# A change to a kernel

A Trainium2 kernel in raw Bass. Each change is traced through the code before it is run; then its result is given, and at the end why.

## The inputs

From the reference program:

~~~python
D_MODEL = 1024
BATCH = 1
SEQ = 256
DEPTH = 2
HEAD_DIM = 64
N_HEADS_SB = 8
N_HEADS_MOBA = 8
W_SB = N_HEADS_SB * HEAD_DIM
W_MOBA = N_HEADS_MOBA * HEAD_DIM
N_BRANCH = 2
IN_COLS = 3 * W_SB + 3 * W_MOBA + N_BRANCH * D_MODEL
SB_Q_BLOCK = 128
MOBA_BLOCK = 256
MOBA_TOPK = 3
MOBA_Q_CHUNK = 16
REL_BUCKETS = 32
REL_MAX_DIST = 128
D_FF = 3584
N_EXPERTS = 8
TOP_K = 2
D_FF_EXPERT = 3584
N_DENSE = (DEPTH + 1) // 2
N_MOE = DEPTH // 2
N_MOD = 6
EPS = 1e-6
NEG_INF = -1e30
kernel_name = 'hybrid_stickbreak_moba_moe_block'
_drawn_inputs = setup_inputs
def setup_inputs(seed: int = 0) -> dict:
    key = jax.random.key(seed)
    ks = jax.random.split(key, 20)
    f32 = jnp.float32
    def w(k, shape, fan_in, mult=1.0):
        return jax.random.normal(k, shape, f32) * (mult * fan_in ** -0.5)
    def gain(k, shape):
        return 1.0 + 0.05 * jax.random.normal(k, shape, f32)
    return {
        'x': jax.random.normal(ks[0], (BATCH, SEQ, D_MODEL), f32),
        'c': jax.random.normal(ks[1], (BATCH, D_MODEL), f32),
        'w_mod': w(ks[2], (DEPTH, D_MODEL, N_MOD * D_MODEL), D_MODEL, 0.5),
        'b_mod': 0.01 * jax.random.normal(ks[3], (DEPTH, N_MOD * D_MODEL), f32),
        'g_mix_pre': gain(ks[4], (DEPTH, D_MODEL)),
        'g_mix_post': gain(ks[5], (DEPTH, D_MODEL)),
        'g_ffn_pre': gain(ks[6], (DEPTH, D_MODEL)),
        'g_ffn_post': gain(ks[7], (DEPTH, D_MODEL)),
        'w_in': w(ks[8], (DEPTH, D_MODEL, IN_COLS), D_MODEL),
        'w_proj_sb': w(ks[9], (DEPTH, W_SB, D_MODEL), W_SB),
        'w_proj_moba': w(ks[10], (DEPTH, W_MOBA, D_MODEL), W_MOBA),
        'w_out': w(ks[11], (DEPTH, D_MODEL, D_MODEL), D_MODEL),
        'rel_bias': 0.5 * jax.random.normal(ks[12], (REL_BUCKETS, N_HEADS_MOBA), f32),
        'w1_dense': w(ks[13], (N_DENSE, D_MODEL, D_FF), D_MODEL),
        'w3_dense': w(ks[14], (N_DENSE, D_MODEL, D_FF), D_MODEL),
        'w2_dense': w(ks[15], (N_DENSE, D_FF, D_MODEL), D_FF),
        'w_router': w(ks[16], (N_MOE, D_MODEL, N_EXPERTS), D_MODEL),
        'w1_moe': w(ks[17], (N_MOE, N_EXPERTS, D_MODEL, D_FF_EXPERT), D_MODEL),
        'w3_moe': w(ks[18], (N_MOE, N_EXPERTS, D_MODEL, D_FF_EXPERT), D_MODEL),
        'w2_moe': w(ks[19], (N_MOE, N_EXPERTS, D_FF_EXPERT, D_MODEL), D_FF_EXPERT),
    }
def setup_inputs(seed=0):
    import zlib
    import numpy as np
    out = dict(_drawn_inputs(seed))
    spreads = {}
    factors = {}
    for name, (base, spread) in spreads.items():
        noise = np.random.default_rng([zlib.crc32(name.encode()), seed]).standard_normal(out[name].shape)
        drawn = base * np.exp(spread * noise) if base else spread * noise
        out[name] = __import__('jax').numpy.asarray(drawn.astype(out[name].dtype))
    for name, factor in factors.items():
        out[name] = (out[name] * factor).astype(out[name].dtype)
    return out
~~~

## The kernel

This version passes the check below. Parts that the changes do not touch are left out, as marked.

~~~python
from contextlib import ExitStack
import concourse.bass as bass
from concourse import mybir
F32 = mybir.dt.float32
F32R = mybir.dt.float32r
I32 = mybir.dt.int32
ALU = mybir.AluOpType
ACT = mybir.ActivationFunctionType
AX = mybir.AxisListType.X
P = 128
D = 1024
KC = D // P
S = 256
C = S // P
DH = 64
# ... lines 16 to 21 left out
E = 8
EXTRA = 3
ITEMS = E + EXTRA
# ... lines 25 to 46 left out
def _ring():
# ... lines 48 to 57 left out
    assert next(mods, None) is None
    return order
MOD_COLUMNS = _mod_columns()
RING = _ring()
RING_POS = {entry: pos for pos, entry in enumerate(RING)}
MODS_AFTER = {s: [] for s in range(MOE0)}
for _pos, (_kind, _n) in enumerate(RING):
# ... lines 65 to 71 stand in the diff
        def sem(name):
            return ctx.enter_context(nc.semaphore(name))
        raw = sb("raw", [P, RAW, UNIT])
        whi = sb("whi", [P, SPLIT, UNIT], F32R)
        wlo = sb("wlo", [P, SPLIT, UNIT], F32R)
        condb = sb("condb", [P, D])
        x_eps = sb("x", [P, C, D + 1])
        x = x_eps[:, :, 0:D]
# ... lines 80 to 83 left out
        wide = sb("wide", [P, 2 * C * D])
        gates = wide[:].rearrange("p (c n) -> p c n", c=C)
        xn = wide[:, 0:C * D].rearrange("p (c n) -> p c n", c=C)
        yacc = wide[:, C * D:2 * C * D].rearrange("p (c n) -> p c n", c=C)
# ... lines 88 to 93 left out
        merged = qk[:, 0:C * D].rearrange("p (c n) -> p c n", c=C)
# ... lines 95 to 97 left out
        rows = qk[:, 2048:3072]
# ... lines 99 to 104 left out
        yrow = gdiag
        first_rows = wide[:, C * D:2 * C * D].rearrange("p (c n) -> p c n", c=C)
        second_rows = wide[:, 0:C * D].rearrange("p (c n) -> p c n", c=C)
        bias = sb("bias", [P, HEADS, S])
        gate = sb("gate", [P, D])
# ... lines 110 to 116 left out
        iota = sb("iota", [P, P])
# ... lines 118 to 137 left out
        posI = sb("posI", [P, C, ITEMS + 1])
        wI = sb("wI", [P, C, ITEMS + 1])
        cur = sb("cur", [P, 2, C])
        ctl = sb("ctl", [P, 2 + ITEMS])
        ctli = sb("ctli", [P, 2 + ITEMS], I32)
        tokid = sb("tokid", [P, C])
        jrow = sb("jrow", [P, ITEMS])
        wpair = sb("wpair", [P, 2, C])
# ... lines 146 to 151 stand in the diff
        memR = sb("memR", [P, C, E], F32R)
        upperR = sb("upperR", [P, P], F32R)
        onesR = sb("onesR", [P, P], F32R)
        rowsM = qk[0:DEPTH * MODS, 2048:2048 + P]
# ... lines 156 to 160 left out
        bank = [ps[:, i, :] for i in range(8)]
# ... lines 162 to 267 left out
        cur_done = sem("cur_done")
        gat_done = sem("gat_done")
        gath_done = sem("gath_done")
        tokid_set = sem("tokid_set")
# ... lines 272 to 277 stand in the diff
        elo_done = sem("elo_done")
        yg_done = sem("yg_done")
        yrow_done = sem("yrow_done")
        yrow_free = sem("yrow_free")
        pair_done = sem("pair_done")
        spare_set = sem("spare_set")
# ... lines 284 to 287 left out
        zero_out = sem("zero_out")
# ... lines 289 to 296 left out
        def place(s):
            return RING_POS[("unit", s)] if s < MOE0 else s + MOD_UNITS
        def dma_value(s, r):
            return 16 * (place(s) // RAW + 1) + r * 16
        def slot(s):
            return place(s) % RAW
# ... lines 303 to 310 left out
        def wait_at_least(eng, semaphore, value):
            if not isinstance(value, int) or value > 0:
                eng.wait_ge(semaphore, value)
        def split_hi(act, s, r=0, halves=(0, 1)):
# ... lines 315 to 317 left out
            for h in halves:
                part = slice(h * D, (h + 1) * D)
                nc.scalar.activation(whi[:, home(s), part], raw[:, slot(s), part], ACT.Copy).then_inc(hi_done, 1)
        def split_lo(dve, s, r=0, halves=(0, 1)):
            if 0 in halves:
                wait_at_least(dve, unit_used, freed(s, r))
            for h in halves:
                part = slice(h * D, (h + 1) * D)
# ... lines 326 to 328 left out
        def mod_columns(dve, i, rows=(0, 1)):
            pos = RING_POS[("mod", i)]
            dve.wait_ge(raw_full[pos % RAW], 16 * (pos // RAW + 1))
            for n in rows:
                m = MOD_COLUMNS[i][n]
                tile = raw[:, pos % RAW, n * D:(n + 1) * D]
                nc.vector.scalar_tensor_tensor(tile, tile, 1.0, condb[:], ALU.mult, ALU.mult,
# ... lines 336 to 369 left out
        def _(sp):
            def load(s, r, src):
                sp.wait_ge(lo_done, splits(s, r) * 2 - (2 * RAW - 2))
                sp.dma_start(raw[:, slot(s), :], src).then_inc(raw_full[slot(s)], 16)
            sp.dma_start(gate[0:1, :], c_d).then_inc(cond_in, 16)
            for c in range(C):
                sp.dma_start(x[:, c, :], x_d[0, c * P:(c + 1) * P, :]).then_inc(x_in[c], 16)
            for pos, (kind, n) in enumerate(RING):
                if pos >= RAW:
                    was, m = RING[pos - RAW]
                    if was == "unit" and m in WHOLE:
                        sp.wait_ge(unit_used, m + 1)
                    elif was == "unit":
                        sp.wait_ge(lo_done, 2 * splits(m) + 2)
                    else:
                        sp.wait_ge(mod_done, 2 * m + 2)
                src = pre_units[n] if kind == "unit" else mod_units[n]
                if pos < 2:
                    sp.dma_start(raw[:, pos, 0:D], src[:, 0:D]).then_inc(unit0_in if pos else mod0_in, 16)
                    sp.dma_start(raw[:, pos, D:UNIT], src[:, D:UNIT]).then_inc(raw_full[pos], 16)
                else:
                    sp.dma_start(raw[:, pos % RAW, :], src).then_inc(raw_full[pos % RAW], 16)
                if pos == 7:
                    sp.wait_ge(dist_sb, 1)
                    sp.dma_start(dist_scratch[:, 0:DIST], distb[:, 0:DIST]).then_inc(dist_out, 16)
                if pos == 24:
                    sp.dma_start(wr[:], w_router[0].rearrange("(k p) e -> p k e", p=P)).then_inc(wr_in, 16)
                if pos == 11:
                    sp.wait_ge(dist_out, 16)
                    sp.dma_start(bias[:], bass.AP(dist_scratch.tensor, 0, [[1, P], [384, HEADS], [1, S]]))\
                        .then_inc(bias_in, 16)
            def load_block(item, e, b):
                for j in range(6):
                    load(BLOCK0 + 6 + j, item * FBLK + b, moe_units[e * FFN_UNITS + b * 6 + (4 + j)])
# ... lines 404 to 410 stand in the diff
                if p is not None:
                    store_rows(p)
                with sp.Fori(2, FBLK - 1) as b:
                    load_block(item, e, b)
            def load_down(item, prev, first):
                for j in range(2):
                    load(BLOCK0 + first + j, item * FBLK, moe_units[prev * FFN_UNITS + (FFN_UNITS - 2 + j)])
            def load_item(item, e, prev, p):
                for j in range(4):
                    load(BLOCK0 + j, item * FBLK, moe_units[e * FFN_UNITS + j])
                load_down(item, prev, 4)
                load_later_blocks(item, e, p)
            for j in range(4):
                load(MOE0 + j, 0, moe_units[j])
            load_later_blocks(0, 0)
            sp.wait_ge(ctl_done, 1)
            more = sp.value_load(ctli[0:1, 1:2], min_val=E - 1, max_val=ITEMS - 1)
            with sp.Fori(0, more) as p:
                prev = sp.value_load(ctli[0:1, bass.ds(p + 2, 1)], min_val=0, max_val=E - 1)
                e = sp.value_load(ctli[0:1, bass.ds(p + 3, 1)], min_val=0, max_val=E - 1)
                load_item(p + 1, e, prev, p)
            last = sp.value_load(ctli[0:1, bass.ds(more + 2, 1)], min_val=0, max_val=E - 1)
            load_down(more + 1, last, 0)
            sp.wait_ge(x_done, C * 3 + 1)
            sp.dma_start(out_d[0, 0:P, :], x[:, 0, :]).then_inc(x_out, 16)
            for half in range(2):
                cols = slice(half * NB, (half + 1) * NB)
                sp.wait_ge(x_done, C * 3 + half + 2)
                sp.dma_start(out_d[0, P:S, cols], x[:, 1, cols]).then_inc(x_out, 16)
            sp.wait_ge(x_out, 48)
        @block.scalar
        def _(act):
# ... lines 443 to 518 left out
            def router_transition():
# ... lines 520 to 537 left out
                for c in range(C):
                    act.wait_ge(xn_done, C * 3 + c + 1)
                    act.dma_start(xn_rows[c * P:(c + 1) * P, :], xn[:, c, :]).then_inc(rows_out, 16)
# ... lines 541 to 563 left out
            def mixer(l):
                base = MIX1 if l else MIX0
                def block_out(i):
# ... lines 567 to 569 left out
                    else:
                        act.wait_ge(unit_used, base + (8 if l == 0 and i == 3 else 2 * i + 2))
# ... lines 572 to 678 left out
            act.dma_start(relx[0:BUCKETS, :], rel_bias).then_inc(rel_in, 16)
            act.dma_start(onehot, onehot_d).then_inc(rel_in, 16)
# ... lines 681 to 689 left out
            nc.scalar.activation(condb[:, NB:D], bank[7], ACT.Silu).then_inc(cond_done, 1)
# ... lines 691 to 732 left out
            def tokens(item, half, pair):
                act.wait_ge(gath_done, item * 2 + (half + 1))
# ... lines 735 to 738 left out
            def expert_hi(item, half):
                ks = slice(4 * half, 4 * half + 4)
                act.wait_ge(h32e_done, item * KC + (4 * half + 4 - KC))
# ... lines 742 to 745 left out
            first_tokens(1)
            split_hi(act, MOE0 + LEAD)
            act.wait_ge(yg_done, 12)
            for half in range(2):
# ... lines 750 to 757 stand in the diff
                if p is None:
                    for j in range(4):
                        if j:
# ... lines 761 to 766 left out
                for b in range(1 if p is None else 0, FBLK):
                    s0 = BLOCK0 + 6 * b
                    for j in range(6):
# ... lines 770 to 773 left out
                        if p is None and (b, j) == (1, 2):
# ... lines 775 to 780 left out
                        if (b, j) == (1, 0) and p is not None:
                            act.wait_ge(unit_used, number(s0, r))
                            act.wait_ge(yrow_free, p * 16 + 16)
                            for half in range(2):
                                sums(p, half)
                        if b in (4, 5) and j in (2, 3):
                            act.wait_ge(elo_done, n * 2 + 2)
                            tokens(n + 1, b - 4, j - 2)
            item(0)
            act.wait_ge(ctl_done, 1)
            more = act.value_load(ctli[0:1, 1:2], min_val=E - 1, max_val=ITEMS - 1)
            with act.Fori(0, more) as p:
                item(p + 1, p)
# ... lines 794 to 798 left out
            act.wait_ge(yrow_free, more * 16 + 16)
            last_squares()
        @block.vector
        def _(dve):
            links = [0]
            def link(ins):
                links[0] += 1
                ins.then_inc(dve_link, 1)
                dve.wait_ge(dve_link, links[0])
            def normed(n, c):
                dve.wait_ge(rstd_done, C * n + c + 1)
                nc.vector.tensor_scalar(xn[:, c, :], x[:, c, :], rstd[:, c:c + 1], None, ALU.mult).then_inc(xn_done, 1)
            def first_norm():
                dve.wait_ge(cond_done, 2)
                for n, landed in enumerate((mod0_in, raw_full[0])):
                    dve.wait_ge(landed, 16)
                    m = MOD_COLUMNS[0][n]
                    tile = raw[:, 0, n * D:(n + 1) * D]
                    nc.vector.scalar_tensor_tensor(tile, tile, 1.0, condb[:], ALU.mult, ALU.mult,
# ... lines 818 to 821 left out
                for k in range(KC):
# ... lines 823 to 825 left out
                    nc.vector.scalar_tensor_tensor(A[:, k:k + 1], modT[:, SC[0] + k:SC[0] + k + 1], 1.0,
                                                   colsB[:, G_PRE[0] + k:G_PRE[0] + k + 1], ALU.add, ALU.mult)\
# ... lines 828 to 862 left out
            def hidden_b(n, c):
# ... lines 864 to 869 left out
                for k in range(4, KC):
                    nc.vector.tensor_scalar(h32[:, k, c * P:(c + 1) * P],
                                            bank[T_BANK[n][c] + 1][:, (k - 4) * P:(k - 3) * P], A[:, k:k + 1],
                                            modT[:, SH[n] + k:SH[n] + k + 1], ALU.mult, ALU.add).then_inc(h32b, 1)
# ... lines 874 to 881 left out
            def gated_y(q, i):
# ... lines 883 to 889 left out
                nc.vector.tensor_tensor(merged[:, c, cols], yacc[:, c, cols] if q == 1 else bank[Y_BANK[q][i]],
                                        gate[:, cols], ALU.mult).then_inc(yg_done, 1)
            def residual(q, c):
                dve.wait_ge(yg_done, 4 * q + 2 * c + 2)
                dve.wait_ge(ry_done, C * q + c + 1)
                nc.vector.scalar_tensor_tensor(x[:, c, :], merged[:, c, :], rstd[:, 4 + c:5 + c], x[:, c, :],
                                               ALU.mult, ALU.add).then_inc(x_done, 1)
# ... lines 897 to 956 left out
            def router_weights():
# ... lines 958 to 964 left out
                nc.vector.tensor_tensor(wrA[:], wr[:], wide(A[:]), ALU.mult).then_inc(wsum_done, 1)
            def gate_columns(q):
                dve.wait_ge(mod_done, 2 * GT_UNITS[q])
                link(nc.vector.tensor_tensor(gcol[:], modT[:, GT[q]:GT[q] + KC], colsM[:, GT[q]:GT[q] + KC], ALU.add))
                nc.vector.tensor_tensor(gcol[:], gcol[:], colsB[:, G_POST[q]:G_POST[q] + KC], ALU.mult).then_inc(gd_done, 1)
# ... lines 970 to 973 left out
            def mixer(l):
                base = MIX1 if l else MIX0
                q = 2 * l
                def after_scores(p):
# ... lines 978 to 998 left out
                    for s in range(2):
                        if p >= 4:
# ... lines 1001 to 1003 left out
                            nc.vector.tensor_scalar(eb[:, s, 0:S], eb[:, s, 0:S], rs[:, 2 * s:2 * s + 1], None,
                                                    ALU.mult).then_inc(mo_p, 1)
                            nc.vector.tensor_scalar(eb[:, s, S:384], eb[:, s, S:384], rs[:, 2 * s + 1:2 * s + 2],
                                                    None, ALU.mult).then_inc(mo_p, 1)
# ... lines 1008 to 1029 left out
                def merge_first(half):
                    for c in range(C):
                        dve.wait_ge(sig_done, 4 * l + 2 * half + 1)
                        dve.wait_ge(unit_used, base + 21 + 2 * half)
                        nc.vector.tensor_tensor(merged[:, c, half * NB:(half + 1) * NB], bank[MERGE_BANK[l][2 * half] + c][:],
                                                gates[:, c, half * NB:(half + 1) * NB], ALU.mult).then_inc(mg_evac, 1)
                def merge_second(half):
                    for c in range(C):
                        dve.wait_ge(sig_done, 4 * l + 2 * half + 2)
                        dve.wait_ge(unit_used, base + 22 + 2 * half)
# ... lines 1040 to 1130 left out
            for c in range(C):
# ... lines 1132 to 1136 left out
                nc.vector.tensor_tensor(hid[:, c, :], silu[:, c, :], bank[2 + c][:], ALU.mult).then_inc(g_done, 1)
# ... lines 1138 to 1167 left out
            def wide8(v):
                return v.broadcast_to([P, C, E])
            ids8 = ids[:].rearrange("p (a e) -> p a e", a=1).broadcast_to([P, C, E])
            dve.wait_ge(lg_done, 1)
            dve.wait_ge(rstd_done, C * 4)
            for c in range(C):
                links[0] += 1
                nc.vector.scalar_tensor_tensor(lg[:, c, :], bank[4][:, c * P:c * P + E], rstd[:, c:c + 1], off[:], ALU.mult,
# ... lines 1176 to 1193 left out
            nc.vector.scalar_tensor_tensor(posI[:, :, 0:E], bank[5][:, 0:C * E].rearrange("p (c e) -> p c e", c=C), 1.0,
                                           mem, ALU.add, ALU.mult).then_inc(cur_done, 1)
            def slots_of(src):
                for c in range(C):
                    nc.vector.tensor_scalar(gat[:, c, :], iota[:], src[:, c:c + 1], None, ALU.is_equal)\
                        .then_inc(gat_done, 1)
# ... lines 1200 to 1206 stand in the diff
                dve.wait_ge(ehi_done, item * 2 + (half + 1))
                nc.vector.tensor_tensor(hlo[:, ks, 0:P], h32e[:, ks, :], hhi[:, ks, 0:P].bitcast(F32), ALU.subtract)\
                    .then_inc(elo_done, 1)
            def first_tokens(half):
                dve.wait_ge(gath_done, half + 1)
                for k in range(4 * half + 2, 4 * half + 4):
                    nc.vector.tensor_scalar(h32e[:, k, :], bank[3 + 2 * half][:, (k % 2) * P:(k % 2 + 1) * P],
                                            A[:, k:k + 1],
                                            modT[:, SH[3] + k:SH[3] + k + 1], ALU.mult, ALU.add).then_inc(tok_dve, 1)
# ... lines 1216 to 1221 left out
            dve.wait_ge(cur_done, 1)
# ... lines 1223 to 1235 left out
            link(nc.vector.tensor_tensor(w2, ex, w1, ALU.mult))
            link(nc.vector.tensor_tensor(comb, oh1, wide8(w1), ALU.mult))
            link(nc.vector.tensor_tensor(t5, oh2, wide8(w2), ALU.mult))
# ... lines 1239 to 1241 left out
            def token_rows(step):
                work = at2[:, 1, 0, 0:5 * C * ITEMS].rearrange("p (n c i) -> p n c i", n=5, c=C)
                valid, row, low, high, junk = (work[:, i, :, :] for i in range(5))
                far = float(2 ** 16)
                place = posI[:, :, 0:ITEMS]
                if step == 0:
                    dve.wait_ge(ctl_done, 1)
                    link(nc.vector.tensor_scalar(valid, place, 1.0, None, ALU.is_ge))
# ... lines 1250 to 1257 stand in the diff
                    link(nc.vector.scalar_tensor_tensor(high, valid, far, row, ALU.mult, ALU.add))
                if step == 5:
                    link(nc.vector.tensor_reduce(rpair[:, 0, :], low, AX, ALU.min))
                if step == 6:
                    link(nc.vector.tensor_reduce(rpair[:, 1, :], high, AX, ALU.max))
                if 7 <= step < 11:
                    i, c = divmod(step - 7, C)
                    key = high if i else low
                    link(nc.vector.scalar_tensor_tensor(junk[:, c, :], key[:, c, :], rpair[:, i, c:c + 1],
                                                        wI[:, c, 1:ITEMS + 1], ALU.is_equal, ALU.mult,
# ... lines 1268 to 1271 left out
                if step == 13:
                    nc.vector.tensor_copy(ipair[:], rpair[:].rearrange("p i c -> p (i c)")).then_inc(pair_done, 1)
            def item(n, p=None):
                if p is None:
# ... lines 1276 to 1281 left out
                for b in range(1 if p is None else 0, FBLK):
                    s0 = BLOCK0 + 6 * b
                    for j in range(6):
# ... lines 1285 to 1288 left out
                        if p is None and (b, j) == (1, 2):
                            ffn_glo(1, 0, 0, *expert_hidden(0))
                        if j == 5:
                            ffn_glo(1, n * FBLK + b, 0, *expert_hidden(b))
                        split_lo(dve, s0 + j + LEAD, r)
                        if j == 3:
# ... lines 1295 to 1307 stand in the diff
            with dve.Fori(0, more) as p:
                item(p + 1, p)
            nc.vector.tensor_copy(cur[:, 0, :], posI[:, :, bass.ds(more, 1)].rearrange("p c o -> p (c o)"))\
# ... lines 1311 to 1317 stand in the diff
            for half in range(2):
                dve.wait_ge(yhi_done, half + 1)
                ks = slice(4 * half, 4 * half + 4)
                nc.vector.tensor_tensor(ylo[:, ks, :], bank[4 + half][:].rearrange("p (a n) -> p a n", a=4),
                                        yhi[:, ks, :].bitcast(F32), ALU.subtract).then_inc(ylo_done, 1)
            def last_add(c):
                for half in range(2):
                    cols = slice(half * NB, (half + 1) * NB)
                    dve.wait_ge(comb_ps, 2 * half + c + 1)
                    nc.vector.scalar_tensor_tensor(first_rows[:, c, cols], bank[(0 if c else 2) + half][:],
                                                   cur[:, 1, c:c + 1], first_rows[:, c, cols], ALU.mult, ALU.add)\
                        .then_inc(comb_add, 1)
            def last_gated(c):
                for half in range(2):
                    cols = slice(half * NB, (half + 1) * NB)
                    dve.wait_ge(comb_add, 2 * c + half + 1)
                    nc.vector.tensor_tensor(merged[:, c, cols], first_rows[:, c, cols], gate[:, cols], ALU.mult)\
# ... lines 1335 to 1345 left out
            for half in range(2):
                cols = slice(half * NB, (half + 1) * NB)
                nc.vector.scalar_tensor_tensor(x[:, 1, cols], merged[:, 1, cols], rstd[:, 5:6], x[:, 1, cols], ALU.mult,
                                               ALU.add).then_inc(x_done, 1)
        @block.gpsimd
        def _(pool):
            links = [0]
            def link(ins):
                links[0] += 1
# ... lines 1355 to 1367 stand in the diff
                links[0] += 1
            nc.gpsimd.memset(nhalf[:], -0.5).then_inc(pool_link, 1)
            links[0] += 1
            nc.gpsimd.memset(x_eps[:, :, D:D + 1], 32 * EPS ** 0.5).then_inc(eps_set, 1)
            pool.wait_ge(pool_link, links[0])
            def select(tile, op, step, channel, base, fill):
                return nc.gpsimd.affine_select(out=tile, in_=tile, compare_op=op, fill=fill, base=base,
                                               pattern=[[step, P]], channel_multiplier=channel)
# ... lines 1376 to 1422 left out
            def extra_items():
# ... lines 1424 to 1431 left out
                link(nc.gpsimd.tensor_scalar(cnt, rt[:, 11, 0, :], float(P), None, ALU.is_gt))
# ... lines 1433 to 1436 left out
                link(nc.gpsimd.tensor_scalar(ctl[:, 1:2], ctl[:, 1:2], float(E - 1), None, ALU.add))
                for i in range(EXTRA):
                    link(nc.gpsimd.tensor_scalar(sel, pre, float(i), None, ALU.is_equal))
                    link(nc.gpsimd.tensor_tensor(sel, sel, cnt, ALU.mult))
                    for c in range(C):
                        link(nc.gpsimd.tensor_tensor(a[:, c, :], pos[:, c, :], sel, ALU.mult))
                        link(nc.gpsimd.tensor_tensor(b[:, c, :], comb[:, c, :], sel, ALU.mult))
                    total(posI[:, :, E + i:E + i + 1], a)
                    link(nc.gpsimd.tensor_scalar(posI[:, :, E + i], posI[:, :, E + i], -float(P), None, ALU.add))
                    total(wI[:, :, E + 1 + i:E + 2 + i], b)
                    link(nc.gpsimd.tensor_tensor(a[:, 0, :], sel, ids[:], ALU.mult))
                    total(ctl[:, 2 + E + i:3 + E + i].rearrange("p (a b) -> p a b", a=1), a[:, 0:1, :])
                link(nc.gpsimd.tensor_copy(ctl[:, 2:2 + E], ids[:]))
                nc.gpsimd.tensor_copy(ctli[:, 1:2 + ITEMS], ctl[:, 1:2 + ITEMS]).then_inc(ctl_done, 1)
# ... lines 1451 to 1455 left out
            for i in range(4):
                nc.gpsimd.memset(wide[:, C * D + i * NB:C * D + (i + 1) * NB], 0.0).then_inc(yadd_done, 1)
# ... lines 1458 to 1460 left out
            pool.wait_ge(cnt_sb, 2)
            pool.wait_ge(mg_evac, 16)
            nc.gpsimd.memset(first_rows[:, 0, :], 0.0).then_inc(zero_set, 1)
            extra_items()
# ... lines 1465 to 1484 stand in the diff
                                             bass.IndirectOffsetOnAxis(ap=ipair[:, c:c + 1], axis=0)).then_inc(first_in, 16)
            for c in range(C):
                nc.gpsimd.indirect_dma_start(second_rows[:, c, :], None, y_rows,
                                             bass.IndirectOffsetOnAxis(ap=ipair[:, C + c:C + c + 1], axis=0))\
                    .then_inc(second_in[c], 16)
            pool.wait_ge(first_in, 16 * C)
            def weigh(c, i):
                if i:
                    pool.wait_ge(second_in[c], 16)
                side = second_rows if i else first_rows
                link(nc.gpsimd.tensor_scalar(side[:, c, :], side[:, c, :], wpair[:, i, c:c + 1], None, ALU.mult))
            def add_rows(c, quarter, s=None):
                if s is not None:
                    pool.wait_ge(unit_used, number(s, more * FBLK) + 1)
                cols = slice(quarter * S, (quarter + 1) * S)
                nc.gpsimd.tensor_tensor(first_rows[:, c, cols], first_rows[:, c, cols], second_rows[:, c, cols], ALU.add)\
# ... lines 1501 to 1514 left out
        def _(pe):
# ... lines 1516 to 1546 left out
            def rows_half(s, a_hi, a_lo, kcs, out, first, last, c, between=None):
                w_hi, w_lo = unit(s, NB)
                cs = slice(c * P, (c + 1) * P)
                for k in range(4):
                    if c == 0 and k == 2:
                        rest(s)
                    if k == 2 and between is not None:
# ... lines 1554 to 1596 left out
            def mixer(l):
                base = MIX1 if l else MIX0
# ... lines 1599 to 1653 left out
                def scores(p):
                    if p == 0:
                        pe.wait_ge(onepass, 2)
                    for s in range(2):
                        z = bank[4 + 2 * (p % 2) + s]
                        rows = slice(s * DH, (s + 1) * DH)
# ... lines 1660 to 1688 left out
                def weighted(p):
# ... lines 1690 to 1694 left out
                    for s in range(2):
                        rows = slice(s * DH, (s + 1) * DH)
# ... lines 1697 to 1930 left out
            for c in range(C):
# ... lines 1932 to 1934 left out
                for k in range(KC):
                    pe.wait_ge(h32b if k >= 4 else h32a, KC * 2 + 4 * c + 4)
                    ins = nc.tensor.matmul(bank[4][:, c * P:(c + 1) * P].rearrange("p (a e) -> p a e", e=E),
                                           h32[:, k, c * P:(c + 1) * P],
                                           wrA[:, k, :].rearrange("p (a e) -> p a e", a=1).broadcast_to([P, P // E, E]),
# ... lines 1940 to 1952 left out
            def gather(item, half):
                pe.wait_ge(gat_done, item * 2 + 2)
# ... lines 1955 to 1961 left out
                ins.then_inc(gath_done, 1)
            def rows_T(item, half):
                pe.wait_ge(rows_in, item * 16)
                for k in range(4):
# ... lines 1966 to 1973 stand in the diff
                ins.then_inc(idx_ps, 1)
            pe.wait_ge(xn_done, C * 4)
            for half in range(2):
                gather(0, half)
            def item(n, p=None):
                r = n * FBLK
                for b in range(FBLK):
                    t = n * FBLK + b
                    apart = p is None and b == 0
                    s0 = MOE0 if apart else BLOCK0 + 6 * b
                    for j in range(4 if apart else 6):
# ... lines 1985 to 1991 left out
                                pe.wait_ge(cnt_sb, 1)
                        if p is None and (b, j) == (1, 2):
                            pe.wait_ge(gate_sb, 8)
# ... lines 1995 to 2002 stand in the diff
                            pe.wait_ge(gl_done, t + base_of[1])
                            if b == 1 and p is not None:
                                pe.wait_ge(yrow_done, p * 2 + 2)
# ... lines 2006 to 2009 left out
            item(0)
            pe.wait_ge(ctl_done, 1)
            more = pe.value_load(ctli[0:1, 1:2], min_val=E - 1, max_val=ITEMS - 1)
            with pe.Fori(0, more) as p:
                item(p + 1, p)
            r = more * FBLK + FBLK
            pe.wait_ge(gl_done, r + base_of[1])
            g_hi, g_lo = expert_hidden(FBLK - 1)
            for half in range(2):
                cols = slice(half * NB, (half + 1) * NB)
                for j in range(2):
# ... lines 2021 to 2023 left out
                    w_hi, w_lo = unit(BLOCK0 + j, D)
                    for k in range(2):
                        ins = three(bank[4 + half][:], g_hi[:, 2 * j + k, :], g_lo[:, 2 * j + k, :], w_hi[:, k, cols],
# ... lines 2027 to 2033 stand in the diff
            pe.wait_ge(gatT_sb, 1)
            pe.wait_ge(h32e_done, more * KC + KC)
            for half in range(2):
# ... lines 2037 to 2058 left out
def _tiles(w, rows, cols):
    import numpy as np
    r, n = w.shape
    w = w.reshape(r // rows, rows // P, P, n // cols, cols).transpose(0, 3, 2, 1, 4)
    return np.ascontiguousarray(w.reshape(r // rows, n // cols, P, rows // P * cols))
def _mixer_units(layer, w_in, w_psb, w_pmo, w_out):
# ... lines 2065 to 2071 left out
    proj = np.stack([_tiles(w_psb, 512, NB)[0], _tiles(w_pmo, 512, NB)[0]], axis=1).reshape(-1, P, UNIT)
    return np.concatenate([first, proj, _tiles(w_out, 512, NB).reshape(-1, P, UNIT)])
def _ffn_units(w1, w3, w2):
    import numpy as np
    up1, up3, down = _tiles(w1, 512, NB), _tiles(w3, 512, NB), _tiles(w2, 256, D)[:, 0]
# ... lines 2077 to 2083 left out
def _layout(inputs):
    import numpy as np
    w_mod = inputs["w_mod"]
    columns = w_mod.transpose(0, 2, 1).reshape(DEPTH * MODS, P, D)
    mods = np.stack([np.concatenate([columns[m], columns[n]], axis=1) for m, n in MOD_COLUMNS])
# ... lines 2089 to 2097 left out
    out.update({k: inputs[k] for k in ("rel_bias", "w_router")})
    out["w_moe"] = moe
    return out
def kernel(**inputs):
# ... lines 2102 to 2106 left out
    arrays = {f"in_{name}": np.ascontiguousarray(a) for name, a in laid.items()}
    arrays["in_bucket_onehot"] = _bucket_onehot()
    args = [nc.dram_tensor(k, a.shape, mybir.dt.from_np(a.dtype), kind="ExternalInput").ap()
            for k, a in arrays.items()]
# ... lines 2111 to 2117 stand in the diff
~~~

## The check

Each version is built for the chip and then run in the instruction-level simulator with its race detector on. The run must end, and the outputs must be finite and agree with the reference within bounds. A version can fail by a data race, a semaphore race, a deadlock, NaN or inf, wrong values, a read of memory that it has not written, or a refusal by the build. The simulator fills memory that was never written with NaN and refuses most reads of bytes that still belong to an earlier tile.

## Change 1, to the kernel above

~~~diff
--- before.py
+++ after.py
@@ -65,7 +65,7 @@
     if _kind == "mod" and _pos:
         MODS_AFTER[max(n for kind, n in RING[:_pos] if kind == "unit")].append(_n)
 def build(nc, x_d, c_d, mod_units, b_mod, g_rows, pre_units,
-          rel_bias, w_router, moe_units, onehot_d, dist_scratch, xn_rows, y_rows, out_d):
+          rel_bias, w_router, moe_units, onehot_d, dist_scratch, xn_rows, y_rows, tok_rows, out_d):
     with ExitStack() as ctx:
         def sb(name, shape, dt=F32):
             return ctx.enter_context(nc.sbuf_tensor(name, shape, dt))
@@ -146,6 +146,9 @@
         rpair = sb("rpair", [P, 2, C])
         ipair = sb("ipair", [P, 2 * C], mybir.dt.uint32)
         idx = sb("idx", [P, 1], mybir.dt.uint32)
+        tokI = sb("tokI", [P, C], mybir.dt.uint32)
+        idx_all = sb("idx_all", [P, ITEMS + 1], mybir.dt.uint32)
+        tok_table = tok_rows.rearrange("(p i) o -> p (i o)", p=P)
         spare = sb("spare", [P, 1])
         top8 = sb("top8", [P, C, E])
         idx8 = sb("idx8", [P, C, E], mybir.dt.uint32)
@@ -272,6 +275,10 @@
         rows_out = sem("rows_out")
         rows_in = sem("rows_in")
         idx_ps = sem("idx_ps")
+        tok_set = sem("tok_set")
+        table_zero = sem("table_zero")
+        table_out = sem("table_out")
+        table_in = sem("table_in")
         idx_sb = sem("idx_sb")
         h32e_done = sem("h32e_done")
         ehi_done = sem("ehi_done")
@@ -404,7 +411,7 @@
             def store_rows(p):
                 sp.wait_ge(zero_out, 16)
                 sp.wait_ge(yrow_done, p * 2 + 2)
-                sp.dma_start(y_rows.rearrange("(i p) d -> i p d", p=P)[p], yrow).then_inc(yrow_free, 16)
+                sp.dma_start(y_rows.rearrange("(p i) d -> i p d", p=P)[p], yrow).then_inc(yrow_free, 16)
             def load_later_blocks(item, e, p=None):
                 for b in range(2):
                     load_block(item, e, b)
@@ -750,8 +757,10 @@
                 act.wait_ge(gps_done, 2 * 3 + half + 1)
                 nc.scalar.activation(gate[:, half * NB:(half + 1) * NB], bank[GATE_BANK[3] + half], ACT.Copy).then_inc(gate_sb, 1)
             act.wait_ge(zero_set, 1)
-            act.dma_start(y_rows[(E - 1) * P:ITEMS * P, :].rearrange("(i p) d -> p i d", p=P),
-                          first_rows[:, 0:1, :].broadcast_to([P, EXTRA + 1, D])).then_inc(zero_out, 16)
+            act.dma_start(y_rows.rearrange("(p i) d -> p i d", p=P)[:, E - 1:ITEMS + 1, :],
+                          first_rows[:, 0:1, :].broadcast_to([P, EXTRA + 2, D])).then_inc(zero_out, 16)
+            act.wait_ge(tok_set, 2)
+            act.dma_start(tok_table, idx_all[:]).then_inc(table_zero, 16)
             def sums(p, half):
                 nc.scalar.activation(yrow[:, half * NB:(half + 1) * NB], bank[4 + half], ACT.Copy).then_inc(yrow_done, 1)
             def item(n, p=None):
@@ -1200,7 +1209,7 @@
             def expert_slots(item):
                 nc.vector.tensor_copy(cur[:, 0, :], posI[:, :, bass.ds(item, 1)].rearrange("p c o -> p (c o)"))\
                     .then_inc(cur_done, 1)
-                dve.wait_ge(cur_done, item + 1)
+                dve.wait_ge(cur_done, 2)
                 slots_of(cur[:, 0, :])
             def expert_lo(item, half):
                 ks = slice(4 * half, 4 * half + 4)
@@ -1250,8 +1259,9 @@
                 if step == 1:
                     link(nc.vector.scalar_tensor_tensor(valid, place, float(P), valid, ALU.is_le, ALU.mult))
                 if step == 2:
-                    link(nc.vector.tensor_tensor(row, place, jrow[:].rearrange("p (c i) -> p c i", c=1)
-                                                 .broadcast_to([P, C, ITEMS]), ALU.add))
+                    link(nc.vector.scalar_tensor_tensor(row, place, float(ITEMS + 1),
+                                                        jrow[:].rearrange("p (c i) -> p c i", c=1)
+                                                        .broadcast_to([P, C, ITEMS]), ALU.mult, ALU.add))
                 if step == 3:
                     link(nc.vector.scalar_tensor_tensor(low, valid, -far, row, ALU.mult, ALU.add))
                 if step == 4:
@@ -1295,13 +1305,17 @@
                             ffn_g(1, n * FBLK + b, number(s0, r) + 4)
                         if p is None and b >= 3 and j < 4:
                             token_rows(4 * (b - 3) + j)
-                        if (b, j) == (2, 1):
+                        if p is None and (b, j) == (2, 1):
+                            dve.wait_ge(gath_done, 2)
+                            expert_slots(1)
+                        if (b, j) == (3, 1):
                             if p is None:
-                                dve.wait_ge(gath_done, 2)
-                            expert_slots(n + 1)
-                        if (b, j) == (3, 1):
-                            dve.wait_ge(idx_ps, n + 1)
-                            nc.vector.tensor_copy(idx[:], bank[7][:, S:S + 1]).then_inc(idx_sb, 1)
+                                dve.wait_ge(idx_ps, 1)
+                                nc.vector.tensor_copy(idx[:], bank[7][:, S:S + 1]).then_inc(idx_sb, 1)
+                            else:
+                                dve.wait_ge(table_in, 16)
+                                dve.wait_ge(gath_done, n * 2 + 2)
+                                nc.vector.tensor_copy(idx[:], idx_all[:, bass.ds(p + 2, 1)]).then_inc(idx_sb, 1)
             item(0)
             dve.wait_ge(ctl_done, 1)
             more = dve.value_load(ctli[0:1, 1:2], min_val=E - 1, max_val=ITEMS - 1)
@@ -1311,7 +1325,7 @@
                 .then_inc(cur_done, 1)
             nc.vector.tensor_copy(cur[:, 1, :], wI[:, :, bass.ds(more + 1, 1)].rearrange("p c o -> p (c o)"))\
                 .then_inc(wcur_done, 1)
-            dve.wait_ge(cur_done, more + 3)
+            dve.wait_ge(cur_done, 3)
             slots_of(cur[:, 0, :])
             dve.wait_ge(gatT_ps, 1)
             nc.vector.tensor_copy(gatT, bank[7][:, 0:S].rearrange("p (c s) -> p c s", c=C)).then_inc(gatT_sb, 1)
@@ -1355,13 +1369,15 @@
                 ins.then_inc(pool_link, 1)
                 pool.wait_ge(pool_link, links[0])
             nc.gpsimd.memset(relx, NEG).then_inc(relx_set, 1)
+            nc.gpsimd.iota(tokI[:], pattern=[[P, C]], base=0, channel_multiplier=1).then_inc(tok_set, 1)
+            nc.gpsimd.memset(idx_all[:], 0).then_inc(tok_set, 1)
             nc.gpsimd.iota(tokid[:], pattern=[[P, C]], base=0, channel_multiplier=1,
                            allow_small_or_imprecise_dtypes=True).then_inc(tokid_set, 1)
             nc.gpsimd.iota(iota[:], pattern=[[1, P]], base=1, channel_multiplier=0,
                            allow_small_or_imprecise_dtypes=True).then_inc(const, 1)
             nc.gpsimd.iota(ids[:], pattern=[[1, E]], base=0, channel_multiplier=0,
                            allow_small_or_imprecise_dtypes=True).then_inc(const, 1)
-            nc.gpsimd.iota(jrow[:], pattern=[[P, ITEMS]], base=-1, channel_multiplier=0,
+            nc.gpsimd.iota(jrow[:], pattern=[[1, ITEMS]], base=-(ITEMS + 1), channel_multiplier=0,
                            allow_small_or_imprecise_dtypes=True).then_inc(yrow_free, 16)
             for tile, value in ((ident[:], 0.0), (upper, 1.0), (lower, -1.0)):
                 nc.gpsimd.memset(tile, value).then_inc(pool_link, 1)
@@ -1465,20 +1481,29 @@
             def fetch(n):
                 pool.wait_ge(idx_sb, n + 1)
                 pool.wait_ge(gath_done, n * 2 + 2)
-                wait_at_least(pool, spare_set, n)
+                wait_at_least(pool, spare_set, 0 if isinstance(n, int) else n + 1)
                 nc.gpsimd.tensor_tensor(spare[:], tokid[:, 0:1], tokid[:, 1:2], ALU.add).then_inc(spare_set, 1)
                 nc.gpsimd.indirect_dma_start(rows, None, xn_rows, bass.IndirectOffsetOnAxis(ap=idx[:, 0:1], axis=0))\
                     .then_inc(rows_in, 16)
             pool.wait_ge(ctl_done, 1)
             pool.wait_ge(rows_out, 16 * C)
             fetch(0)
+            pool.wait_ge(pair_done, 1)
+            pool.wait_ge(table_zero, 16)
+            pool.wait_ge(spare_set, 1)
+            nc.gpsimd.tensor_tensor(spare[:], tokid[:, 0:1], tokid[:, 1:2], ALU.add).then_inc(spare_set, 1)
+            for i in range(2):
+                for c in range(C):
+                    nc.gpsimd.indirect_dma_start(tok_rows, bass.IndirectOffsetOnAxis(ap=ipair[:, i * C + c:i * C + c + 1], axis=0),
+                                                 tokI[:, c:c + 1], None).then_inc(table_out, 16)
+            pool.wait_ge(table_out, 16 * 2 * C)
+            nc.gpsimd.dma_start(idx_all[:], tok_table).then_inc(table_in, 16)
             more = pool.value_load(ctli[0:1, 1:2], min_val=E - 1, max_val=ITEMS - 1)
             with pool.Fori(0, more) as p:
                 fetch(p + 1)
-            pool.wait_ge(pair_done, 1)
             pool.wait_ge(xn_done, C * 4)
             pool.wait_ge(yrow_free, more * 16 + 16)
-            pool.wait_ge(spare_set, more + 1)
+            pool.wait_ge(spare_set, more + 2)
             nc.gpsimd.tensor_tensor(spare[:], tokid[:, 0:1], tokid[:, 1:2], ALU.add).then_inc(spare_set, 1)
             for c in range(C):
                 nc.gpsimd.indirect_dma_start(first_rows[:, c, :], None, y_rows,
@@ -1966,8 +1991,8 @@
                     kk = 4 * half + k
                     ins = nc.tensor.transpose(bank[2 + half][:, k * P:(k + 1) * P], rows[:, kk * P:(kk + 1) * P], ident[:])
                 ins.then_inc(gath_done, 1)
-            def slot_tokens(n):
-                pe.wait_ge(gat_done, n * 2 + 4)
+            def slot_tokens():
+                pe.wait_ge(gat_done, 4)
                 for c in range(C):
                     ins = nc.tensor.matmul(bank[7][:, S:S + 1], gat[:, c, :], tokid[:, c:c + 1], start=c == 0,
                                            stop=c == C - 1)
@@ -1995,8 +2020,8 @@
                             hidden_T(1, 0, 0)
                         if j < 4:
                             up(1, s0 + j, r, j % 2, j // 2)
-                        if (b, j) == (3, 0):
-                            slot_tokens(n)
+                        if p is None and (b, j) == (3, 0):
+                            slot_tokens()
                         if b in (4, 5) and j == 2:
                             rows_T(n + 1, b - 4)
                         if j == 4:
@@ -2027,7 +2052,7 @@
                                     w_lo[:, k, cols], False, j == 1 and k == 1, check=False)
                 ins.then_inc(drained, 1)
                 if half == 0:
-                    pe.wait_ge(gat_done, more * 2 + 6)
+                    pe.wait_ge(gat_done, 6)
                     for c in range(C):
                         ins = nc.tensor.transpose(bank[7][:, c * P:(c + 1) * P], gat[:, c, :], ident[:])
                     ins.then_inc(gatT_ps, 1)
@@ -2111,7 +2136,8 @@
     scratch = nc.dram_tensor("dist_scratch", (HEADS, 384), F32, kind="Internal").ap()
     out = nc.dram_tensor("out_0", (1, S, D), F32, kind="ExternalOutput").ap()
     rows = nc.dram_tensor("xn_rows", (S, D), F32, kind="Internal").ap()
-    sums = nc.dram_tensor("y_rows", (ITEMS * P, D), F32, kind="Internal").ap()
-    build(nc, *args, scratch, rows, sums, out)
+    sums = nc.dram_tensor("y_rows", ((ITEMS + 1) * P, D), F32, kind="Internal").ap()
+    tokens = nc.dram_tensor("tok_rows", ((ITEMS + 1) * P, 1), mybir.dt.uint32, kind="Internal").ap()
+    build(nc, *args, scratch, rows, sums, tokens, out)
     r = run(nc, [arrays], core_ids=[0])
     return r.results[0]["out_0"]
~~~

### Trace

1. The hunks, in order.
 - `build` gains `tok_rows`.
 - New SBUF: `tokI` [128,2], `idx_all` [128,12], both uint32. `tok_table` is a [128,12] view of the DRAM table.
 - Four semaphores: `tok_set`, `table_zero`, `table_out`, `table_in`.
 - `store_rows` stores to row q*12+i instead of i*128+q.
 - Zero fill covers i = 7..11. A second ACT DMA copies `idx_all` to `tok_table`.
 - `expert_slots` waits `cur_done` 2. `row` becomes place*12+`jrow`.
 - DVE `item`: slots only in item 0; later `idx` comes from `idx_all`. Final waits are `cur_done` 3 and `gat_done` 6.
 - Pool: new iota, memset, `jrow` pattern, `spare_set` counts, four scatters, table reload; the `pair_done` wait moves forward.
 - PE: `slot_tokens` in item 0 only.
 - Host: `y_rows` becomes 1536 rows; `tok_rows` is (1536,1).

2. Row numbering. `jrow` = i-12 and `place` is 1-based, so place 1 of item 3 gives 12+3-12 = 3, which is q=0, i=3. Place 128 of item 10 gives 1536+10-12 = 1534, within 1536. `store_rows(p)` takes index p of the i axis of "(p i) d -> i p d", so partition q goes to row 12q+p. The two agree.

3. Do the `far` keys still separate valid rows? An invalid member of an expert can have place up to 256, row about 3070. An unused extra has place -128, row about -1540. A valid `low` lies at -65536..-64001 and a valid `high` at 65536..67071, so min and max still choose valid entries, exactly in fp32. The two rows of one token differ mod 12, so `is_equal` matches one weight only. Which item is first may change, but each weight follows its own key and the sum is symmetric. Lines 1268 to 1271, which take `far` out again, are left out.

4. Zero rows. Slice `E - 1:ITEMS + 1` is 7:12, five entries, and `broadcast_to([P, EXTRA + 2, D])` is five. The last item `more` is 7..10 and is never stored, so its rows must read zero: they do. `store_rows` waits `zero_out` 16 before overwriting any of them. Items 0..6 are all stored, 128 rows each, before the final gathers, which wait `yrow_free` more*16+16. No unwritten row is read.

5. Slot counters on DVE. `cur_done` is 1 from the first positions, 2 from `expert_slots(1)`, 3 from the final copy; the waits are 1, 2, 3. `gat_done` grows by C=2 per `slots_of`: 2, 4, 6. PE waits 2 in `gather(0)`, 4 in `slot_tokens`, 6 before the final transpose. These are exact.

6. Can the final `slots_of` overwrite `gat` under a reader? Its last reader in the loop is `slot_tokens` in item 0, whose `idx_ps` 1 DVE awaits at (3,1) of item 0. For bank 7, DVE reads column S before signalling the later `gat_done` 6 that PE awaits. The first overwrite, `expert_slots(1)`, still has `gath_done` 2. Closed by these waits.

7. The removed `idx_ps` n+1 wait protected `idx` from being overwritten during the previous indirect DMA. The new wait is `gath_done` n*2+2. For n=1 that is 4, reached when `rows_T(1,0)` and `rows_T(1,1)` finish, and those wait `rows_in` 16, so the fetch that read `idx` has landed. For n=more, `gath_done` 2*more+2 follows `rows_in` 16*more. The same argument holds on every trip.

8. The removed PE wait `gat_done` n*2+4 ordered PE behind DVE's (2,1) in later items. Could another PE write need it? `rows_T(n+1,0)` at b=4 waits `rows_in` (n+1)*16, hence `fetch(n)`, hence `idx_sb` n+1, raised by DVE at (3,1). That gives a later order at b=4. Other PE reuse between (3,0) and b=4 goes through `up` and hidden waits; their bodies are left out.

9. Is the column correct? At n=p+1 the next item is p+2, and the code reads `bass.ds(p + 2, 1)`. First trip: column 2. Last trip: more+1, at most 11, inside 12 columns. That column holds no valid slot, so it is zero and the surplus gather reads token 0's row, in bounds. `ipair[:, i * C + c]` belongs to token 128c+partition, and `tokI[:, c]` is base 0, step 128, channel 1: the same number. Empty slots stay 0, as the former matmul gave.

10. Pool order and `spare_set`. `fetch(0)` skips its wait and makes 1. The extra `tensor_tensor` waits 1 and makes 2. `fetch(1)` waits n+1=2 and makes 3; `fetch(p+1)` waits p+2 against a total of p+2. At the end the total is more+2 and the wait is more+2. Each wait needs all earlier increments.

11. Does the moved `pair_done` wait deadlock? DVE step 13 falls at b=6, j=1 of item 0. Before that, item 0 needs `rows_T(1,·)` at b=4,5, served by `fetch(0)`, issued ahead of the wait. DVE first awaits `table_in` in item 1 at (3,1), after `pair_done`. ACT's `table_zero` DMA needs `zero_set` and `tok_set` 2, both from earlier Pool code. No cycle appears.

12. Table hazards. ACT reads `idx_all` after `tok_set` 2, so both memset and `tokI` iota are complete. Pool waits `table_zero` 16, which also orders `tokI` before the scatters. The reload waits `table_out` 64, the full total of four DMAs, so it reads landed DRAM and rewrites `idx_all` after ACT's read. DVE waits `table_in` 16. The Trainium skill's DMA page requires just this completion wait for a dependent DMA.

13. The four scatters are not ordered among themselves. Do they touch the same rows? Each token/item pair owns one row: positions are unique within an item and rows of different items differ mod 12. That page also demands unique indices within one scatter; the same fact gives it. A detector that treated an indirect destination as the whole tensor would object, but the printed accesses are disjoint.

14. Operands. Pool iota and memset act on uint32 SBUF; scatter offsets are [P,1] uint32 as in the gathers; source [128,1] matches a one-element row. DVE copies small integers, exact in fp32. `scalar_tensor_tensor` has one immediate and two SBUF tensors. SBUF growth is 56 bytes per partition before padding. Whether iota without the imprecise flag accepts uint32 is not printed; an integer output has no evident need of it.

15. Weighing: every counter, index and buffer reuse traced closes. The riskiest new access is the set of concurrent scatters into `tok_rows`, kept apart by distinct rows and closed for the reader by `pool.wait_ge(table_out, 16 * 2 * C)`. The residual risks are detector granularity and the uint32 iota. The version is expected to pass.

Verdict before the run: it passes the check (chance of passing: 79 in 100).

### Result

The version passed the check. It also gave the right result on a Trainium2 chip.

## Why change 1 passed

A near version was refused by the build:

~~~text
ValueError: Your last dimension for tok_rows ap.ap=[[1, 128], [128, 12]] isn't contiguous! This results in O(n) DMAs for 1 element each. Fix or silence with `dma_start(..., allow_slow_non_contiguous=True)` or `with nc.allow_non_contiguous_dma(reason=...)`, which add [1, 1] padding
  line 2140, in kernel: build(nc, *args, scratch, rows, sums, tokens, out)
  line 448, in build: @block.scalar
  line 763, in _: act.dma_start(tok_table, idx_all[:]).then_inc(table_zero, 16)
~~~

From that version to this one:

~~~diff
--- before.py
+++ after.py
@@ -149,5 +149,5 @@
         tokI = sb("tokI", [P, C], mybir.dt.uint32)
         idx_all = sb("idx_all", [P, ITEMS + 1], mybir.dt.uint32)
-        tok_table = tok_rows.rearrange("(i p) o -> p (i o)", p=P)
+        tok_table = tok_rows.rearrange("(p i) o -> p (i o)", p=P)
         spare = sb("spare", [P, 1])
         top8 = sb("top8", [P, C, E])
@@ -412,5 +412,5 @@
                 sp.wait_ge(zero_out, 16)
                 sp.wait_ge(yrow_done, p * 2 + 2)
-                sp.dma_start(y_rows.rearrange("(i p) d -> i p d", p=P)[p], yrow).then_inc(yrow_free, 16)
+                sp.dma_start(y_rows.rearrange("(p i) d -> i p d", p=P)[p], yrow).then_inc(yrow_free, 16)
             def load_later_blocks(item, e, p=None):
                 for b in range(2):
@@ -758,6 +758,6 @@
                 nc.scalar.activation(gate[:, half * NB:(half + 1) * NB], bank[GATE_BANK[3] + half], ACT.Copy).then_inc(gate_sb, 1)
             act.wait_ge(zero_set, 1)
-            act.dma_start(y_rows[(E - 1) * P:ITEMS * P, :].rearrange("(i p) d -> p i d", p=P),
-                          first_rows[:, 0:1, :].broadcast_to([P, EXTRA + 1, D])).then_inc(zero_out, 16)
+            act.dma_start(y_rows.rearrange("(p i) d -> p i d", p=P)[:, E - 1:ITEMS + 1, :],
+                          first_rows[:, 0:1, :].broadcast_to([P, EXTRA + 2, D])).then_inc(zero_out, 16)
             act.wait_ge(tok_set, 2)
             act.dma_start(tok_table, idx_all[:]).then_inc(table_zero, 16)
@@ -1260,6 +1260,7 @@
                     link(nc.vector.scalar_tensor_tensor(valid, place, float(P), valid, ALU.is_le, ALU.mult))
                 if step == 2:
-                    link(nc.vector.tensor_tensor(row, place, jrow[:].rearrange("p (c i) -> p c i", c=1)
-                                                 .broadcast_to([P, C, ITEMS]), ALU.add))
+                    link(nc.vector.scalar_tensor_tensor(row, place, float(ITEMS + 1),
+                                                        jrow[:].rearrange("p (c i) -> p c i", c=1)
+                                                        .broadcast_to([P, C, ITEMS]), ALU.mult, ALU.add))
                 if step == 3:
                     link(nc.vector.scalar_tensor_tensor(low, valid, -far, row, ALU.mult, ALU.add))
@@ -1377,5 +1378,5 @@
             nc.gpsimd.iota(ids[:], pattern=[[1, E]], base=0, channel_multiplier=0,
                            allow_small_or_imprecise_dtypes=True).then_inc(const, 1)
-            nc.gpsimd.iota(jrow[:], pattern=[[P, ITEMS]], base=-1, channel_multiplier=0,
+            nc.gpsimd.iota(jrow[:], pattern=[[1, ITEMS]], base=-(ITEMS + 1), channel_multiplier=0,
                            allow_small_or_imprecise_dtypes=True).then_inc(yrow_free, 16)
             for tile, value in ((ident[:], 0.0), (upper, 1.0), (lower, -1.0)):
@@ -2136,5 +2137,5 @@
     out = nc.dram_tensor("out_0", (1, S, D), F32, kind="ExternalOutput").ap()
     rows = nc.dram_tensor("xn_rows", (S, D), F32, kind="Internal").ap()
-    sums = nc.dram_tensor("y_rows", (ITEMS * P, D), F32, kind="Internal").ap()
+    sums = nc.dram_tensor("y_rows", ((ITEMS + 1) * P, D), F32, kind="Internal").ap()
     tokens = nc.dram_tensor("tok_rows", ((ITEMS + 1) * P, 1), mybir.dt.uint32, kind="Internal").ap()
     build(nc, *args, scratch, rows, sums, tokens, out)
~~~

The easiest break was the layout of the token table. The near version viewed it with `tok_rows.rearrange("(i p) o -> p (i o)", p=P)`, and the build refused `act.dma_start(tok_table, idx_all[:])`. The message prints `[[1, 128], [128, 12]]`: the last dimension steps 128 elements, so each of the 1536 words moves alone. The rule comes from the message. The Trainium skill's DMA page agrees that a strided last dimension costs one descriptor per element and advises a rearrangement, though it does not call the pattern illegal.

`tok_rows.rearrange("(p i) o -> p (i o)", p=P)` gives partition q the adjacent words 12q to 12q+11. That forces one numbering everywhere, because the same `ipair` drives the scatter and the final gathers of `y_rows`. So `store_rows` uses "(p i) d", the zero fill takes `E - 1:ITEMS + 1`, `row` multiplies place by `float(ITEMS + 1)`, `jrow` starts at `-(ITEMS + 1)`, and `y_rows` grows to 1536 rows. Place 1 of item 3 then gives row 3, which is partition 0, i 3.

The reload is ordered by `pool.wait_ge(table_out, 16 * 2 * C)`, the full 64. Changing the view while leaving the numbering old would probably give wrong rows (not run).

The trace in hindsight. The forecast was right. Steps 2, 4, 9 and 12 decided it: row numbering, zero rows, table column and completion waits. Step 3 is false in two ends: "-65536..-64001" is -65536..-64002, and "65536..67071" is 65536..67070, since the largest valid row is 1534. The keys still separate.

Step 14 tested dtypes and shapes but not whether the last dimension of `tok_table` is contiguous, the one property on which the near version was refused; the forecast held without that check.

Step 3 rested partly on the left-out removal of `far`, step 8 on left-out bodies. The pass settles that the checker accepts the uint32 iota and the four scatters. The right result on the chip agrees, but does not prove every order there.

To carry over. When a change adds a DMA between an SBUF tile and a rearranged DRAM view, write out the view's steps and check that the last dimension is contiguous. If the cure renumbers rows, follow the new numbering through each store, zero fill, index computation and tensor size that shares those indices.
